# A change to a kernel

A Trainium2 kernel in raw Bass. Each change is traced through the code before it is run; then its result is given, and at the end why.

## The inputs

From the reference program:

~~~python
D_MODEL = 1024
BATCH = 1
SEQ = 256
DEPTH = 2
HEAD_DIM = 64
MIX_WIDTH = D_MODEL
MOBA_HEADS = 6
MLSTM_HEADS = 4
SWA_Q_HEADS = 6
SWA_KV_HEADS = 2
MOBA_WIDTH = MOBA_HEADS * HEAD_DIM
MLSTM_WIDTH = MLSTM_HEADS * HEAD_DIM
SWA_Q_WIDTH = SWA_Q_HEADS * HEAD_DIM
SWA_KV_WIDTH = SWA_KV_HEADS * HEAD_DIM
MOBA_BLOCK = 256
MOBA_TOPK = 3
MOBA_Q_CHUNK = 64
MLSTM_CHUNK = 64
CONV_WIDTH = 4
SWA_WINDOW = 128
ROPE_THETA = 10000.0
D_FF = 4 * D_MODEL
NORM_EPS = 1e-6
IN_SPLITS = (MOBA_WIDTH, MOBA_WIDTH, MOBA_WIDTH, SWA_Q_WIDTH, SWA_KV_WIDTH, SWA_KV_WIDTH, 2 * MLSTM_WIDTH, MLSTM_WIDTH, MLSTM_WIDTH, MLSTM_HEADS, MLSTM_HEADS)
IN_WIDTH = sum(IN_SPLITS)
GRID_W = 64
CTX_LEN = 256
N_Q_HEADS = 8
N_KV_HEADS = 2
GQA_GROUP = N_Q_HEADS // N_KV_HEADS
ATTN_WIDTH = N_Q_HEADS * HEAD_DIM
KV_WIDTH = N_KV_HEADS * HEAD_DIM
CONV_GROUPS = 4
CONV_WIDTH_2 = CONV_GROUPS * 64
CONV_K = 3
FOURIER_GROUPS = 4
FOURIER_GROUP_DIM = 64
N_BRANCHES = 3
D_FF_2 = 4 * D_MODEL
Q_BLOCK = 128
def setup_inputs(seed=0):
    out = dict(first_inputs(seed))
    for name, value in second_inputs(seed + 1).items():
        if name != "x":
            out[name + "_2"] = value
    return out
def setup_inputs(seed=0):
    import zlib
    import numpy as np
    out = dict(_drawn_inputs(seed))
    spreads = {}
    factors = {'conv_b': 4.109,
     'igate_b': 41.654,
     'mlstm_norm': 4.577,
     'moba_q_norm': 8.0,
     'moba_k_norm': 8.0,
     'swa_q_norm': 8.0,
     'swa_k_norm': 8.0,
     'swa_sinks': 3.645,
     'ctx_2': 8.0,
     'c_ctx_2': 3.045,
     'b_mod_2': 4.688,
     'g_norm1_2': 4.441,
     'g_norm2_2': 3.526,
     'g_q_2': 8.0,
     'g_k_2': 8.0}
    for name, (base, spread) in spreads.items():
        noise = np.random.default_rng([zlib.crc32(name.encode()), seed]).standard_normal(out[name].shape)
        drawn = base * np.exp(spread * noise) if base else spread * noise
        out[name] = __import__('jax').numpy.asarray(drawn.astype(out[name].dtype))
    for name, factor in factors.items():
        out[name] = (out[name] * factor).astype(out[name].dtype)
    return out
~~~

## The kernel

This version passes the check below. Parts that the changes do not touch are left out, as marked.

~~~python
from contextlib import ExitStack
import numpy as np
import concourse.bass as bass
from concourse import mybir
F32 = mybir.dt.float32
F32R = mybir.dt.float32r
ALU = mybir.AluOpType
ACT = mybir.ActivationFunctionType
AX_X = mybir.AxisListType.X
P = 128
D = 1024
KT = D // P
S = 256
NT = S // P
DEPTH = 2
DH = 64
FF = 4 * D
EPS = 1e-6
ISC = DH ** -0.5
# ... lines 20 to 32 left out
N_IN2 = B_G + 3 * D
QH, KVH = 8, 2
# ... lines 35 to 44 stand in the diff
N_F, N_Q, N_K, N_V = 0, 256, 768, 896
M_SH, M_SC, M_GT = (0, 24), (8, 32), (16, 40)
class Pass:
    def __init__(self, p):
# ... lines 49 to 55 stand in the diff
        self.src = 3 * DEPTH + 4 * p + mini
        self.norm = 2 * DEPTH + 2 * p + mini
        self.pow = 4 * DEPTH + 3 * p + 2 * mini
        self.mlp = DEPTH + p
# ... lines 60 to 104 left out
def build(nc, a, out):
    with ExitStack() as ctx:
        at = [16512]
        def sb(name, shape, dt=F32, where=None):
            size = 4 * int(np.prod(shape[1:]))
            offset = at[0] if where is None else where
            if where is None:
                at[0] += (size + 31) // 32 * 32
            return nc.alloc_sbuf_tensor_at(name, shape, dt, offset=offset)
        def sem(name):
            return ctx.enter_context(nc.semaphore(name))
        RAW = sb("RAW", [P, RAW_N, CW])
        HI = sb("HI", [P, HL_N, CW], F32R)
        LO = sb("LO", [P, HL_N, CW], F32R)
        X = sb("X", [P, NT, D])
        AH = sb("AH", [P, KT, S], F32R)
        AL = sb("AL", [P, KT, S], F32R)
        at_yn = at[0]
        YN = sb("YN", [P, NT, D])
        at_z = at[0]
# ... lines 125 to 132 left out
        PAR = sb("PAR", [P, 256])
        MOD = sb("MOD", [P, DEPTH, 48, 2])
        GN = sb("GN", [P, DEPTH, 4, DH])
        MN = sb("MN", [P, DEPTH, ML_H * DH])
        IFB = sb("IFB", [P, DEPTH, 2 * ML_H])
# ... lines 138 to 144 stand in the diff
        RS = sb("RS", [P, 64])
        NHALF = sb("NHALF", [P, 64])
# ... lines 147 to 177 left out
        DG = sb("DG", [P, NT, ML_H, P], F32, at_ptm)
        SG = sb("SG", [P, 4, S], F32, at_ptm)
# ... lines 180 to 186 stand in the diff
        A12 = sb("A12", [P, 2, 2, S], F32, at_yn)
        YA = sb("YA", [P, NT, 512], F32, at_yn + 4096)
        UB = sb("UB", [P, 3, 2, S], F32, at_pm)
        TM = sb("TM", [P, 2, 512], F32, at_pt)
# ... lines 191 to 193 left out
        CTX = sb("CTX", [P, NT, D])
# ... lines 195 to 198 left out
        GTB = sb("GTB", [P, D])
# ... lines 200 to 207 left out
        PS = ctx.enter_context(nc.psum_tensor("PS", [P, 8, 512], F32))
        s_cst = sem("constants_loaded")
        s_xin = sem("x_loaded")
        s_raw = [sem(f"raw_loaded_{i}") for i in range(RAW_N)]
        s_hi = sem("chunk_high_done")
        s_lo = sem("chunk_split_done")
# ... lines 214 to 222 stand in the diff
        s_cs = sem("silu_c")
        s_av = sem("act_chain")
# ... lines 225 to 228 left out
        s_src = sem("transpose_source")
        s_tp = sem("transposed")
        s_thi = sem("activation_high")
        s_tlo = sem("activation_low")
# ... lines 233 to 236 left out
        s_qtc = sem("qk_transposed_copied")
        s_s = sem("scores")
        s_sm = sem("scores_masked")
        s_nb = sem("row_max")
        s_e = sem("exp_done")
        s_pt = sem("probs_transposed")
        s_pe = sem("probs_copied")
        s_o = sem("head_output")
        s_oe = sem("head_output_copied")
# ... lines 246 to 275 left out
        s_scl = sem("norm_scales")
# ... lines 277 to 300 left out
        def tiled(w, l, r, kt, c, n):
            return w[l, r:r + kt * P, c:c + n].rearrange("(a p) n -> p a n", p=P)
        def mlp_chunks(up, down, l):
            for i in range(4):
# ... lines 305 to 307 left out
                for j in (2 * i, 2 * i + 1):
                    for h in range(2):
                        yield tiled(down, l, 512 * j, 4, 512 * h, 512), 4, 512
# ... lines 311 to 318 stand in the diff
            for c in (C_LQK, C_LQK + 256):
# ... lines 320 to 327 stand in the diff
        def chunks2(q):
# ... lines 329 to 334 stand in the diff
            yield tiled(w, l, 0, KT, B_K, 256), KT, 256
            for j in range(6):
                yield from halves(w, l, B_G + 512 * j)
            for name in ("w_conv_out_2", "w_four_out_2"):
# ... lines 339 to 349 stand in the diff
        @block.sync
        def _(sp):
            sp.dma_start(X[:, :, :], a["x"][0].rearrange("(t p) d -> p t d", p=P)).then_inc(s_xin, 16)
            def load(c, k, src, kt, n):
                sp.wait_ge(s_lo, c + 1)
# ... lines 355 to 375 stand in the diff
                    load(c, c, src, kt, n)
            sp.wait_ge(s_out, 16)
        @block.gpsimd
        def _(pool):
# ... lines 380 to 389 left out
            pool.wait_ge(s_src, 3 * DEPTH - 1)
# ... lines 391 to 399 left out
        def _(act):
            def cast(dst, src):
                return nc.scalar.copy(dst, src)
            chain = [0]
            def link(ins):
                chain[0] += 1
                ins.then_inc(s_av, 1)
                act.wait_ge(s_av, chain[0])
            n_cst = [0]
            def const(dst, src):
# ... lines 410 to 415 stand in the diff
            const(PR0[72:80, :], a["c_ctx_2"].rearrange("(k p) -> k p", p=P))
            const(PR0[80:112, :], a["conv_w"].rearrange("l j (k p) -> (l j k) p", p=P))
            const(PR0[112:120, :], a["conv_b"].rearrange("l (k p) -> (l k) p", p=P))
# ... lines 419 to 430 left out
            assert n_cst[0] == N_CONST
            act.wait_ge(s_par, 1)
            cast(PAR[:, 0:120], PS[:, 6, 0:120])
# ... lines 434 to 439 stand in the diff
                n = chunk_words(k)
                cast(HI[:, k % HL_N, 0:n], RAW[:, k % RAW_N, 0:n]).then_inc(s_hi, 1)
            def ahead(c):
                if c + SPLIT_LEAD < NCH:
                    split(c + SPLIT_LEAD, c + SPLIT_LEAD)
# ... lines 445 to 448 left out
            def high(n, scale=None, shift=None, steps=range(4)):
                for s in steps:
                    act.wait_ge(s_tp, n + s - steps[0] + 1)
                    dst = AH[:, 2 * s:2 * s + 2, :].rearrange("p a n -> p (a n)")
                    if scale is None:
                        cast(dst, PS[:, 6 + s % 2, :]).then_inc(s_thi, 1)
# ... lines 455 to 461 left out
                    cast(dst, TMP[:, s % 2, :]).then_inc(s_thi, 1)
            def copy_group(pair, c, dst, n):
                act.wait_ge(s_used, c + 1 + HL_N)
# ... lines 465 to 471 stand in the diff
                        if j < 4:
                            act.wait_ge(s_used, c + 8 * i + j + 1 + HL_N)
                            nc.scalar.activation(RL[:, j % 2, :], PS[:, 4 + (u + j) % 2, :], ACT.Relu).then_inc(s_rl, 1)
                            act.wait_ge(s_rl, 16 * q + 4 * i + j + 1)
                            nc.scalar.activation(HIDH[:, j // 2, 2 * (j % 2):2 * (j % 2) + 2, :].rearrange("p a n -> p (a n)"),
                                                 RL[:, j % 2, :], ACT.Square).then_inc(s_hh, 1)
# ... lines 478 to 490 stand in the diff
                        copy_group(k // 2 % 2, c0 + k, Z[:, :, 512 * (k // 2):512 * (k // 2) + 512], 512)
                    if k == 3:
                        act.wait_ge(s_gfree, g0 + 4)
                        nc.scalar.activation(QK[:, :, 0:12, :].rearrange("p t h d -> p t (h d)"),
                                             Z[:, :, 0:768], ACT.Square)
                    if k == 6:
                        copy_group(1, c0 + k, Z[:, :, 1536:1792], 256)
                        act.wait_ge(s_gfree, g0 + 6)
                        nc.scalar.activation(QK[:, :, 12:NQK, :].rearrange("p t h d -> p t (h d)"),
                                             Z[:, :, C_SQ:C_SV], ACT.Square).then_inc(s_sq, 1)
                    if k in (7, 8):
                        act.wait_ge(s_used, c0 + k + 1 + HL_N)
                        j = k - 7
                        cast(XP[:, 2 * j:2 * j + 2, 3:3 + S],
                             PS[:, 4 + j, :].rearrange("p (a n) -> p a n", a=2)).then_inc(s_ufree, 1)
                    if k == 10:
                        copy_group(0, c0 + k, Z[:, :, Z_LV:Z_GATE], 512)
                        act.wait_ge(s_gfree, g0 + 7)
# ... lines 509 to 526 left out
                def head_out(h):
                    act.wait_ge(s_o, h0 + h + 1 + 2)
                    col = DH * h if h < MOBA_H else DH * (h + ML_H)
                    cast(YN[:, :, col:col + DH],
                         PS[:, 4 + h % 2, 0:128].rearrange("p (t d) -> p t d", t=2)).then_inc(s_oe, 1)
# ... lines 532 to 548 left out
                for j in range(3):
                    last = cast(PTM[:, j, :, :].rearrange("p a n -> p (a n)"), PS[:, 3 + j, :])
                last.then_inc(s_mtc, 1)
                nc.scalar.activation(Z[:, :, Z_LO:Z_GATE], Z[:, :, Z_LO:Z_GATE], ACT.Sigmoid).then_inc(s_so, 1)
# ... lines 553 to 566 stand in the diff
            def keys_out(qk, j, ctx):
                act.wait_ge(s_qt2, j + 1)
                cast(KTB[:, :, S * ctx:S * ctx + S],
                     PS[:, 6, :].rearrange("p (a n) -> p a n", a=2)).then_inc(s_qc2, 1)
            def gate_rows(n):
                act.wait_ge(s_gt, n + 1)
# ... lines 573 to 579 stand in the diff
                    high(q.t - 4, *norm_scale(q, 0, 1))
                    ahead(c0 - 1)
                    copy_group(1, c0 - 1, ZN[:, :, N_K:1024], 256)
                    act.wait_ge(s_gfree, q.g + 2)
# ... lines 584 to 588 left out
                    cast(QK2[:, :, 11, :], QK2[:, :, 8, :]).then_inc(s_qw2, 1)
                    keys_out(q.qk - 1, 3 * (q.qk - 1), 1)
                else:
# ... lines 592 to 597 stand in the diff
                    if k < 3:
                        act.wait_ge(s_used, c0 + k + 1 + HL_N)
                        cast(UB[:, k, :, :].rearrange("p a n -> p (a n)"), PS[:, 4 + (q.u + k) % 2, :]).then_inc(s_ufree, 1)
# ... lines 601 to 604 left out
                    if k == 6:
                        copy_group(0, c0 + k, ZN[:, :, N_K:1024], 256)
                        act.wait_ge(s_gfree, g0 + 3 + 2)
# ... lines 608 to 614 left out
                    if k == 7:
                        act.wait_ge(s_fy, q.p + 1)
                        cast(YF[:, :, :].rearrange("p a n -> p (a n)"), PS[:, 6, :]).then_inc(s_fyc, 1)
                    if k >= 8 and k % 2 == 0:
                        j = k // 2 - 4
                        act.wait_ge(s_used, c0 + k + 1 + HL_N)
# ... lines 621 to 623 left out
                    if k == 9:
                        act.wait_ge(s_qk2, q.qk + 1)
                        cast(QK2[:, :, 10, :], QK2[:, :, 9, :])
                        cast(QK2[:, :, 11, :], QK2[:, :, 8, :]).then_inc(s_qw2, 1)
# ... lines 628 to 632 left out
                    for v in units(k):
# ... lines 634 to 640 left out
                        if v >= 4:
                            h, t = divmod(v - 4, 2)
                            act.wait_ge(s_o2, q.att + v - 4 + 1 + 2)
                            cast(YA[:, t, DH * h:DH * h + DH], PS[:, 2 + v % 2, 0:DH]).then_inc(s_oe2, 1)
                act.wait_ge(s_yc, q.p + 1)
                act.wait_ge(s_fyc, q.p + 1)
                act.wait_ge(s_used, c0 + 19 + HL_N)
                cast(AH[:, 0:2, :], YC[:, :, :])
                cast(AH[:, 2:4, :], YF[:, :, :]).then_inc(s_yh, 1)
                high(q.t + 4, steps=(2, 3))
                for k in range(19, 23):
# ... lines 652 to 664 stand in the diff
        @block.vector
        def _(dve):
            chain = [0]
            def link(ins):
                chain[0] += 1
# ... lines 670 to 684 stand in the diff
                tt(LO[:, k % HL_N, 0:n], RAW[:, k % RAW_N, 0:n], HI[:, k % HL_N, 0:n].bitcast(F32),
                   ALU.subtract).then_inc(s_lo, 1)
            def ahead(c):
                if c + SPLIT_LEAD < NCH:
                    split(c + SPLIT_LEAD, c + SPLIT_LEAD)
            def norm(n, m, src):
                dve.wait_ge(s_ss, n + 1)
                ts(MS[:, 0:2], SSQ[:, :], 1.0 / D, EPS, ALU.mult, ALU.add).then_inc(s_ms, 1)
# ... lines 693 to 695 left out
                last.then_inc(s_src, 1)
            def low(n, scaled, steps=range(4)):
                for s in steps:
                    dve.wait_ge(s_thi, n + s - steps[0] + 1)
                    full = TMP[:, s % 2, :] if scaled else PS[:, 6 + s % 2, :]
                    tt(AL[:, 2 * s:2 * s + 2, :].rearrange("p a n -> p (a n)"), full,
                       AH[:, 2 * s:2 * s + 2, :].rearrange("p a n -> p (a n)").bitcast(F32),
                       ALU.subtract).then_inc(s_tlo, 1)
            def add_group(c, half, res=X, gate=None, g=None):
                dve.wait_ge(s_used, c + 1 + HL_N)
                cols = slice(512 * half, 512 * half + 512)
                src = [PS[:, 2 * half + t, :] for t in range(NT)]
                if gate is not None:
                    dve.wait_ge(s_gfree, g + 2)
                    for t in range(NT):
                        last = tt(TM[:, t, :], src[t], gate[:, cols], ALU.mult)
                    link(last)
                    src = [TM[:, t, :] for t in range(NT)]
# ... lines 714 to 720 stand in the diff
                        if j < 4:
                            cols = 2 * (j % 2)
                            hid = HIDH[:, j // 2, cols:cols + 2, :].rearrange("p a n -> p (a n)")
                            dve.wait_ge(s_rl, 16 * q + 4 * i + j + 1)
                            stt(U2[:, j % 2, :], PS[:, 4 + (u + j) % 2, :], 0.0, RL[:, j % 2, :], ALU.max,
                                ALU.mult).then_inc(s_ufree, 1)
                            dve.wait_ge(s_ufree, u + 4 * i + j + 1 + 2)
# ... lines 728 to 741 stand in the diff
                    ahead(c0 + k)
                    if k == 7:
# ... lines 744 to 746 left out
                        ts(MS[:, 0:2 * NQK], MS[:, 0:2 * NQK], 1.0 / DH, EPS, ALU.mult, ALU.add).then_inc(s_ms, 1)
# ... lines 748 to 865 left out
                ts(MS[:, 0:8], MS[:, 0:8], 1.0 / DH, EPS, ALU.mult, ALU.add).then_inc(s_ms, 1)
                dve.wait_ge(s_rs, 4 * l + 3)
                link(tt(hm, hm, RS[:, 0:8].rearrange("p (t h) -> p t h", t=NT).unsqueeze(3)
                        .to_broadcast((P, NT, ML_H, DH)), ALU.mult))
# ... lines 870 to 897 stand in the diff
                w = NT * (10 - h1)
                link(nc.vector.tensor_reduce(MS[:, 0:w].rearrange("p (t h) -> p t h", t=NT), QK2[:, :, h1:10, :],
                                             AX_X, ALU.add))
                ts(MS[:, 0:w], MS[:, 0:w], 1.0 / DH, EPS, ALU.mult, ALU.add).then_inc(s_ms, 1)
            def head_norm(q, m, h1, signal):
# ... lines 903 to 912 left out
                last.then_inc(s_qk2, 1) if signal else link(last)
            def gate_diagonals(q, n, factor):
                gt = MOD[:, q.layer, M_GT[n]:M_GT[n] + 8, q.stream]
                last = stt(DGB[:, :, :], gt.unsqueeze(2).to_broadcast((P, 8, P)), factor,
# ... lines 917 to 924 stand in the diff
                    head_squares(q, q.qk - 1, 8)
# ... lines 926 to 931 stand in the diff
                        dve.wait_ge(s_ufree, q.u + 3 + 2)
                        link(tt(CXP[:, :, 1:1 + S], UB[:, 1, :, :], UB[:, 2, :, :], ALU.mult))
# ... lines 934 to 978 left out
                last.then_inc(s_src, 1)
                low(q.t + 4, False, (2, 3))
                for k in range(19, 23):
                    b, halfs = ((0, (0, 1)), (1, (0, 1)), (2, (0,)), (2, (1,)))[k - 19]
                    ahead(c0 + k)
                    for half in halfs:
                        if b < 2 and half == 0:
                            dve.wait_ge(s_bg, 2 * q.p + b + 1)
                        else:
                            dve.wait_ge(s_used, c0 + k + 1 + HL_N)
# ... lines 989 to 993 left out
                        last.then_inc(s_gfree, 1)
                        if b > 0:
                            dve.wait_ge(s_gfree, g0 + 9 + 2 * b + half + 1 + 2)
                            for t in range(NT):
                                last = tt(M2[:, t, cols], M2[:, t, cols], TM[:, t, :], ALU.add)
                            if b == 2 and half == 1:
                                last.then_inc(s_src, 1)
                            else:
                                link(last)
# ... lines 1003 to 1028 stand in the diff
                    pe.wait_ge(s_tlo, n + s + 1)
                    for k in range(2):
                        for t in range(NT):
# ... lines 1032 to 1038 stand in the diff
                hi = HI[:, k % HL_N, 0:kt * n].rearrange("p (a n) -> p a n", a=kt)
                lo = LO[:, k % HL_N, 0:kt * n].rearrange("p (a n) -> p a n", a=kt)
                return hi, lo
            def tokens_out(c, k, bank, kt, n, ah, al, first, last):
                arrived(c)
                hi, lo = slot(k, kt, n)
                for t in range(NT):
                    o = PS[:, bank + t, 0:n]
                    for j in range(kt):
                        th, tl = ah[:, j, 128 * t:128 * t + 128], al[:, j, 128 * t:128 * t + 128]
                        mm(o, th, hi[:, j, :], start=first and j == 0, stop=False)
                        mm(o, th, lo[:, j, :], start=False, stop=False)
                        ins = mm(o, tl, hi[:, j, :], start=False, stop=last and j == kt - 1)
                ins.then_inc(s_used, 1)
            def features_out(c, k, bank, ah, al):
                arrived(c)
                hi, lo = slot(k, KT, 256)
# ... lines 1056 to 1062 left out
                ins.then_inc(s_used, 1)
            def group(g, c, k, n=512):
                pe.wait_ge(s_gfree, g + 1)
                for h in range(2):
# ... lines 1067 to 1088 stand in the diff
                tokens_out(c0 + 6, 6, 2, KT, 256, AH, AL, True, True)
                for j in range(2):
                    pe.wait_ge(s_ufree, u0 + j + 1)
                    features_out(c0 + 7 + j, 7 + j, 4 + j, AH, AL)
                group(g0 + 4, c0 + 9, 9)
                pe.wait_ge(s_gfree, g0 + 6)
                tokens_out(c0 + LAST1, LAST1, 2, KT, 8, AH, AL, True, True)
                pe.wait_ge(s_qsw, l + 1)
                for j in range(6):
                    pe.wait_ge(s_qtc, 6 * l + j + 1)
                    for k in range(2 if j < 5 else 1):
                        for t in range(NT):
# ... lines 1101 to 1105 left out
                pe.wait_ge(s_qtc, 6 * l + 6 + 2)
                pe.wait_ge(s_gfree, g0 + 6 + 2)
                pe.wait_ge(s_ufree, u0 + 2 + 2)
                def scores(h):
# ... lines 1110 to 1116 left out
                    pe.wait_ge(s_sm, h0 + h + 1)
                    mm(PS[:, h % 2, 0:128], q[:, 0:128], k[:, 0:128], start=True, stop=True)
                    mm(PS[:, h % 2, 128:384], q[:, 128:256], k, start=True, stop=True).then_inc(s_s, 1)
                def turn(h):
                    pe.wait_ge(s_e, h0 + h + 1)
                    pe.wait_ge(s_pe, h0 + h + 1)
# ... lines 1123 to 1151 left out
                pe.wait_ge(s_oe, h0 + 12 + 2)
# ... lines 1153 to 1166 left out
                for h in range(ML_H):
                    o0, o1 = PS[:, 6, 65 * h:65 * h + 65], PS[:, 7, 65 * h:65 * h + 65]
                    mm(o0, PTM[:, 0, h, :], V65[:, 0, h, :], start=True, stop=True)
# ... lines 1170 to 1192 stand in the diff
                    for k in range(2):
                        for t in range(NT):
# ... lines 1195 to 1198 left out
            def gate_rows(n):
                pe.wait_ge(s_dgb, n + 1)
                for j in range(2):
                    last = mm(PS[:, 6 + j, :], ONES, DGB[:, 4 * j:4 * j + 4, :].rearrange("p k n -> p (k n)"),
# ... lines 1203 to 1217 stand in the diff
                pe.wait_ge(s_gfree, g0 + 1)
                tokens_out(c0 + 3, c0 + 3, 0, KT, 256, AH, AL, True, True)
                pe.wait_ge(s_gfree, g0 + 2)
                for h in range(2):
                    half_group(c0 + 4 + h, c0 + 4 + h, 1, h)
                pe.wait_ge(s_gfree, g0 + 3)
# ... lines 1224 to 1231 left out
                for k in range(7, 19):
                    if k % 2:
                        pe.wait_ge(s_gfree, g0 + 3 + (k - 7) // 2 + 2)
# ... lines 1235 to 1248 left out
                    for v in units(k):
# ... lines 1250 to 1263 left out
                        if v >= 4:
# ... lines 1265 to 1267 left out
                            for j in range(n // 128):
                                last = mm(PS[:, 2 + v % 2, 0:DH], PTS[:, v % 2, 128 * j:128 * j + 128],
# ... lines 1270 to 1276 stand in the diff
                    arrived(c)
                    hi, lo = slot(c, 2, D)
                    for half in range(2):
                        pe.wait_ge(s_gfree, g0 + 9 + 2 * b + half + (2 if b == 0 and half == 0 else 1))
# ... lines 1281 to 1287 left out
                        last.then_inc(s_used if half else s_bg, 1)
                for half in range(2):
# ... lines 1290 to 1306 stand in the diff
          "w_four_out_2", "w_attn_out_2", "w_o_2", "w_ff1_2", "w_ff2_2"]
def kernel(**inputs):
# ... lines 1309 to 1311 left out
    arrays, args = {}, {}
    for name in INPUTS:
        v = np.ascontiguousarray(inputs[name])
        arrays[f"in_{name}"] = v
        args[name] = nc.dram_tensor(f"in_{name}", v.shape, mybir.dt.from_np(v.dtype), kind="ExternalInput").ap()
# ... lines 1317 to 1322 stand in the diff
~~~

## The check

Each version is built for the chip and then run in the instruction-level simulator with its race detector on. The run must end, and the outputs must be finite and agree with the reference within bounds. A version can fail by a data race, a semaphore race, a deadlock, NaN or inf, wrong values, a read of memory that it has not written, or a refusal by the build. The simulator fills memory that was never written with NaN and refuses most reads of bytes that still belong to an earlier tile.

## Change 1, to the kernel above

~~~diff
--- before.py
+++ after.py
@@ -35,10 +35,11 @@
 RAW_N, HL_N = 2, 4
 CW = 2048
 SPLIT_LEAD = 3
-CH1 = 48
+MODC = 4
+CH1 = 60
 GR1 = 10
 UC1 = 18
-LAST1 = 11
+LAST1 = MODC + 11
 CH2 = 59
 GR2 = 19
 UC2 = 19
@@ -49,7 +50,12 @@
         self.p, self.layer, self.stream = p, (0, 0, 1)[p], (1, 0, 0)[p]
         mini = p == 2
         self.mini = mini
-        self.c = CH1 * DEPTH + CH2 * p + mini
+        self.c = CH1 * DEPTH + (CH2 + 3 * MODC) * p + mini
+        self.mod = 0 if mini else MODC
+        self.mg = 12 + 6 * p
+        m = self.mod
+        self.c_in, self.c_br, self.c_o, self.c_mlp = (self.c + m, self.c + m + 19, self.c + 2 * m + 23,
+                                                      self.c + 3 * m + 27)
         self.g = GR1 * DEPTH + GR2 * p + mini
         self.u = UC1 * DEPTH + UC2 * p
         self.t = 12 * DEPTH + 14 * p + 4 * mini
@@ -138,7 +144,10 @@
         SK = sb("SK", [P, DEPTH, SWA_H])
         NSK = sb("NSK", [P, DEPTH, SWA_H])
         GQ2 = sb("GQ2", [P, DEPTH, 2, DH])
-        CS = sb("CS", [P, KT, 2])
+        CS = sb("CS", [P, 2, KT])
+        C4 = sb("C4", [P, KT, 4], F32R)
+        ROWS = sb("ROWS", [P, 512])
+        SEL = sb("SEL", [4, 2])
         SGC = sb("SGC", [P, 16])
         SSQ = sb("SSQ", [P, 2])
         MS = sb("MS", [P, 64])
@@ -180,7 +189,6 @@
         SO = sb("SO", [P, NT, ML_H * DH], F32, at_ptm)
         HIDH = sb("HIDH", [P, 2, 4, S], F32R, at_z)
         HIDL = sb("HIDL", [P, 2, 4, S], F32R, at_z + 8192)
-        WM = sb("WM", [P, 2, CW], F32, at_z + 16384)
         GA = sb("GA", [P, NT, 3 * D], F32, at_z)
         ZN = sb("ZN", [P, NT, 1024], F32, at_z + 24576)
         M2 = sb("M2", [P, NT, D], F32, at_z + 24576)
@@ -214,9 +222,11 @@
         s_used = sem("chunk_used")
         s_gfree = sem("group_evacuated")
         s_ufree = sem("ubank_evacuated")
-        s_mod = [sem(f"wmod_loaded_{i}") for i in range(2)]
-        s_modu = sem("wmod_used")
+        s_mrow = sem("mod_rows_copied")
+        s_mcol = sem("mod_columns")
         s_modc = sem("mod_copied")
+        s_c4 = sem("silu_c_split")
+        s_sel = sem("selector_loaded")
         s_init = sem("pool_constants")
         s_par = sem("params_transposed")
         s_parc = sem("params_copied")
@@ -311,8 +321,12 @@
         def halves(w, l, c):
             for h in range(2):
                 yield tiled(w, l, 512 * h, 4, c, 512), 4, 512
+        def mod_chunks(l, g):
+            for j in (g, g + 1):
+                yield from halves(a["w_mod_2"], l, 512 * j)
         def chunks1(l):
             w = a["w_in"]
+            yield from mod_chunks(0, 6 * l)
             for c in (0, 512, 1024):
                 yield from halves(w, l, c)
             yield tiled(w, l, 0, KT, 1536, 256), KT, 256
@@ -320,8 +334,10 @@
                 yield tiled(w, l, 0, KT, c, 256), KT, 256
             yield from halves(w, l, C_LV)
             yield tiled(w, l, 0, KT, C_GATE, 8), KT, 8
+            yield from mod_chunks(0, 6 * l + 2)
             for c in (0, 512):
                 yield from halves(a["w_out"], l, c)
+            yield from mod_chunks(0, 6 * l + 4)
             yield from mlp_chunks(a["w_up"], a["w_down"], l)
         def chunk_words(k):
             return KT * 8 if k < CH1 * DEPTH and k % CH1 == LAST1 else CW
@@ -329,6 +345,8 @@
             w, l = a["w_in_2"], q.layer
             if q.mini:
                 yield tiled(w, l, 0, KT, B_K, 256), KT, 256
+            if q.mod:
+                yield from mod_chunks(1, 6 * q.p)
             for c in (0, 256, 512, B_F):
                 yield tiled(w, l, 0, KT, c, 256), KT, 256
             yield from halves(w, l, B_Q)
@@ -339,11 +357,15 @@
                 yield tiled(a[name], l, 0, 2, 0, D), 2, D
             for j in range(2):
                 yield tiled(a["w_attn_out_2"], l, 0, 4, 512 * j, 512), 4, 512
+            if q.mod:
+                yield from mod_chunks(1, 6 * q.p + 2)
             for j in range(2):
                 yield from halves(a["w_o_2"], l, 512 * j)
+            if q.mod:
+                yield from mod_chunks(1, 6 * q.p + 4)
             yield from mlp_chunks(a["w_ff1_2"], a["w_ff2_2"], l)
-        NCH = CH1 * DEPTH + CH2 * 3 + 1
         LP = PASSES[-1]
+        NCH = LP.c + CH2
         def units(k):
             return range(2 * (k - 10), 2 * (k - 10) + (4 if k == 18 else 2)) if k >= 10 else ()
         block = ctx.enter_context(nc.Block())
@@ -355,21 +377,11 @@
                 dst = RAW[:, k % RAW_N, 0:kt * n].rearrange("p (a n) -> p a n", a=kt)
                 sp.dma_start(dst, src).then_inc(s_raw[k % RAW_N], 16)
             for l in range(DEPTH):
-                m = 0
                 for k, (src, kt, n) in enumerate(chunks1(l)):
                     load(CH1 * l + k, k, src, kt, n)
-                    if l == DEPTH - 1 and k == 16:
+                    if l == DEPTH - 1 and k == 24:
                         sp.wait_ge(s_src, 3 * l + 2)
                         sp.dma_start(CTX[:, :, :], a["ctx_2"][0].rearrange("(t p) d -> p t d", p=P)).then_inc(s_ctx, 16)
-                    if k >= 16:
-                        i, j = divmod(k - 16, 8)
-                        if j in (1, 3, 4, 5, 6, 7):
-                            if m == 0:
-                                sp.wait_ge(s_src, 3 * l + 2)
-                            sp.wait_ge(s_modu, 24 * l + m + 1)
-                            sp.dma_start(WM[:, m % 2, :].rearrange("p (a n) -> p a n", a=KT),
-                                         tiled(a["w_mod_2"], l, 0, KT, 256 * m, 256)).then_inc(s_mod[m % 2], 16)
-                            m += 1
             for q in PASSES:
                 for k, (src, kt, n) in enumerate(chunks2(q)):
                     c = q.c - q.mini + k
@@ -410,6 +422,7 @@
                 act.dma_start(dst, src).then_inc(s_cst, 16)
                 n_cst[0] += 1
             const(CT[:, :], a["constants"])
+            const(SEL[:, :], a["selector"])
             for name, row, n in (("ln1", 0, 16), ("ln2", 16, 16), ("g_norm1_2", 32, 16), ("g_norm2_2", 48, 16)):
                 const(PR0[row:row + n, :], a[name].rearrange("l (k p) -> (l k) p", p=P))
             const(PR0[64:72, :], a["c_2"].rearrange("l (k p) -> (l k) p", p=P))
@@ -434,6 +447,8 @@
             cast(PAR[:, 128:236], PS[:, 7, 0:108]).then_inc(s_parc, 1)
             act.wait_ge(s_parc, 1)
             nc.scalar.activation(SGC[:, :], PAR[:, 64:80], ACT.Sigmoid).then_inc(s_cs, 1)
+            act.wait_ge(s_cs, 2)
+            cast(C4[:, :, 0:2], CS[:, :, :].rearrange("p s k -> p k s")).then_inc(s_c4, 1)
             def split(c, k):
                 act.wait_ge(s_raw[k % RAW_N], 16 * (c // RAW_N + 1))
                 act.wait_ge(s_used, c + 1)
@@ -465,7 +480,15 @@
                 for t in range(NT):
                     last = cast(dst[:, t, :], PS[:, 2 * pair + t, 0:n])
                 last.then_inc(s_gfree, 1)
-            def mlp(q, c, u, ahead):
+            def modulation(g, c):
+                for j in range(MODC):
+                    ahead(c + j)
+                    if j % 2:
+                        act.wait_ge(s_used, c + j + 1 + HL_N)
+                        if g + j // 2 > 0:
+                            act.wait_ge(s_mcol, g + j // 2)
+                        cast(ROWS[0:4, :], PS[0:4, 4 + j // 2, :]).then_inc(s_mrow, 1)
+            def mlp(q, c, u):
                 for i in range(4):
                     for j in range(8):
                         ahead(c + 8 * i + j)
@@ -478,13 +501,14 @@
             for c in range(SPLIT_LEAD):
                 split(c, c)
             for l in range(DEPTH):
-                c0, g0, u0, t0, h0 = CH1 * l, GR1 * l, UC1 * l, 3 * l, 12 * l
+                c0, g0, u0, t0, h0 = CH1 * l + MODC, GR1 * l, UC1 * l, 3 * l, 12 * l
                 if l == 0:
                     act.wait_ge(s_xin, 16)
                 else:
                     act.wait_ge(s_gfree, g0 + 2)
                 sum_squares(X)
                 high(4 * t0, lambda k: PAR[:, 8 * l + k:8 * l + k + 1])
+                modulation(6 * l, c0 - MODC)
                 for k in range(12):
                     ahead(c0 + k)
                     if k in (1, 3, 5):
@@ -553,14 +577,15 @@
                 act.wait_ge(s_h, l + 1)
                 nc.scalar.activation(CV[:, 0:2, :], HM[:, :, :], ACT.Square).then_inc(s_hsq, 1)
                 high(4 * t0 + 4)
+                modulation(6 * l + 2, c0 + 12)
                 for k in range(12, 16):
-                    ahead(c0 + k)
+                    ahead(c0 + MODC + k)
                 act.wait_ge(s_gfree, g0 + 8 + 2)
                 sum_squares(X)
                 high(4 * t0 + 8, lambda k: PAR[:, 16 + 8 * l + k:17 + 8 * l + k])
-                mlp(l, c0 + 16, u0 + 2, ahead)
+                modulation(6 * l + 4, c0 + MODC + 16)
+                mlp(l, c0 + 2 * MODC + 16, u0 + 2)
             act.wait_ge(s_ctx, 16)
-            act.wait_ge(s_scl, 1)
             def norm_scale(q, n, stream):
                 return (lambda k: SCL[:, q.layer, n, k, stream:stream + 1],
                         lambda k: MOD[:, q.layer, M_SH[n] + k, stream:stream + 1])
@@ -573,7 +598,8 @@
                 cast(GTB[:, 0:512], PS[:, 6, :])
                 cast(GTB[:, 512:1024], PS[:, 7, :]).then_inc(s_gtc, 1)
             for q in PASSES:
-                c0, g0, R = q.c, q.g, CTX if q.stream else X
+                c0, g0, R = q.c_in, q.g, CTX if q.stream else X
+                act.wait_ge(s_scl, q.layer + 1)
                 if q.mini:
                     act.wait_ge(s_gfree, q.g - 1 + 2)
                     sum_squares(CTX)
@@ -592,6 +618,8 @@
                     act.wait_ge(s_gfree, q.g + 2)
                 sum_squares(R)
                 high(q.t, *norm_scale(q, 0, q.stream))
+                if q.mod:
+                    modulation(q.mg, q.c)
                 qt0 = 3 * q.p + (1 if q.mini else 0)
                 for k in range(19):
                     ahead(c0 + k)
@@ -652,13 +680,17 @@
                     ahead(c0 + k)
                 high(q.t + 6)
                 gate_rows(2 * q.p)
-                for k in range(23, 27):
-                    ahead(c0 + k)
+                if q.mod:
+                    modulation(q.mg + 2, q.c_br + 4)
+                for k in range(4):
+                    ahead(q.c_o + k)
                 act.wait_ge(s_gfree, g0 + 17 + 2)
                 sum_squares(R)
                 high(q.t + 10, *norm_scale(q, 1, q.stream))
                 gate_rows(2 * q.p + 1)
-                mlp(q.mlp, c0 + 27, q.u + 3, ahead)
+                if q.mod:
+                    modulation(q.mg + 4, q.c_o + 4)
+                mlp(q.mlp, q.c_mlp, q.u + 3)
             act.wait_ge(s_gfree, LP.g + GR2 + 2)
             act.dma_start(out[0].rearrange("(t p) d -> p t d", p=P), X[:, :, :]).then_inc(s_out, 16)
             act.wait_ge(s_out, 16)
@@ -670,15 +702,16 @@
                 ins.then_inc(s_dv, 1)
                 dve.wait_ge(s_dv, chain[0])
             tt, ts, stt = nc.vector.tensor_tensor, nc.vector.tensor_scalar, nc.vector.scalar_tensor_tensor
-            for s, n in ((s_lo, RAW_N), (s_used, HL_N), (s_gfree, 2), (s_ufree, 2), (s_tlo, 2), (s_modu, 2),
-                         (s_modc, 1), (s_qtc, 2), (s_sm, 2), (s_pt, 2), (s_pe, 2), (s_o, 2), (s_oe, 2),
+            for s, n in ((s_lo, RAW_N), (s_used, HL_N), (s_gfree, 2), (s_ufree, 2), (s_tlo, 2), (s_qtc, 2), (s_sm, 2), (s_pt, 2), (s_pe, 2), (s_o, 2), (s_oe, 2),
                          (s_qc2, 2), (s_e2, 2), (s_t2, 2), (s_p2, 2), (s_o2, 2), (s_oe2, 2)):
                 dve.sem_inc(s, n)
             dve.wait_ge(s_cst, 16 * N_CONST)
             link(ts(NSK[:, :, :], SK[:, :, :], -1.0, None, ALU.mult))
             dve.wait_ge(s_cs, 1)
-            tt(CS[:, :, :].rearrange("p k s -> p s k"), PAR[:, 64:80].rearrange("p (s k) -> p s k", s=2),
-               SGC[:, :].rearrange("p (s k) -> p s k", s=2), ALU.mult).then_inc(s_cs, 1)
+            tt(CS[:, :, :].rearrange("p s k -> p (s k)"), PAR[:, 64:80], SGC[:, :], ALU.mult).then_inc(s_cs, 1)
+            dve.wait_ge(s_c4, 1)
+            tt(C4[:, :, 2:4], CS[:, :, :].rearrange("p s k -> p k s"), C4[:, :, 0:2].bitcast(F32),
+               ALU.subtract).then_inc(s_c4, 1)
             def split(c, k):
                 dve.wait_ge(s_hi, c + 1)
                 n = chunk_words(k)
@@ -714,7 +747,16 @@
                 for t in range(NT):
                     last = tt(res[:, t, cols], src[t], res[:, t, cols], ALU.add)
                 last.then_inc(s_gfree, 1)
-            def mlp(q, c, u, modulation=None):
+            def modulation(l, g, c):
+                for j in range(MODC):
+                    ahead(c + j)
+                for j in (g, g + 1):
+                    dve.wait_ge(s_mcol, j + 1)
+                    k = 4 * (j % 12)
+                    tt(MOD[:, l, k:k + 4, :], PS[:, 4 + j % 2, 0:8].rearrange("p (c s) -> p c s", s=2),
+                       PAR[:, 128 + 48 * l + k:132 + 48 * l + k].unsqueeze(2).to_broadcast((P, 4, 2)),
+                       ALU.add).then_inc(s_modc, 1)
+            def mlp(q, c, u):
                 for i in range(4):
                     for j in range(8):
                         ahead(c + 8 * i + j)
@@ -728,14 +770,13 @@
                             dve.wait_ge(s_hh, 16 * q + 4 * i + j + 1)
                             tt(HIDL[:, j // 2, cols:cols + 2, :].rearrange("p a n -> p (a n)"),
                                U2[:, j % 2, :], hid.bitcast(F32), ALU.subtract).then_inc(s_hl, 1)
-                    if modulation is not None:
-                        modulation(i)
             for c in range(SPLIT_LEAD):
                 split(c, c)
             for l in range(DEPTH):
-                c0, g0, u0, t0, h0 = CH1 * l, GR1 * l, UC1 * l, 3 * l, 12 * l
+                c0, g0, u0, t0, h0 = CH1 * l + MODC, GR1 * l, UC1 * l, 3 * l, 12 * l
                 norm(2 * l, 4 * l, X)
                 low(4 * t0, True)
+                modulation(0, 6 * l, c0 - MODC)
                 runs = ((QK[:, :, 0:12, :], Z[:, :, 0:768]), (QK[:, :, 12:NQK, :], Z[:, :, C_SQ:C_SV]))
                 runs = [(q, z.rearrange("p t (h d) -> p t h d", d=DH)) for q, z in runs]
                 for k in range(12):
@@ -870,28 +911,25 @@
                 tt(YN[:, :, MOBA_H * DH:(MOBA_H + ML_H) * DH], HM[:, :, :],
                    MN[:, l:l + 1, :].to_broadcast((P, NT, ML_H * DH)), ALU.mult).then_inc(s_src, 1)
                 low(4 * t0 + 4, False)
+                modulation(0, 6 * l + 2, c0 + 12)
                 for k in range(12, 16):
-                    ahead(c0 + k)
+                    ahead(c0 + MODC + k)
                     if k % 2:
-                        add_group(c0 + k, (k - 12) // 2)
+                        add_group(c0 + MODC + k, (k - 12) // 2)
                 norm(2 * l + 1, 4 * l + 3, X)
                 low(4 * t0 + 8, True)
-                def modulation(i):
-                    dve.wait_ge(s_modu, 24 * l + 6 * i + 6 + 2)
-                    tt(MOD[:, l, 12 * i:12 * i + 12, :], PS[:, 6, 0:24].rearrange("p (c s) -> p c s", s=2),
-                       PAR[:, 128 + 48 * l + 12 * i:140 + 48 * l + 12 * i].unsqueeze(2).to_broadcast((P, 12, 2)),
-                       ALU.add).then_inc(s_modc, 1)
-                mlp(l, c0 + 16, u0 + 2, modulation)
+                modulation(0, 6 * l + 4, c0 + MODC + 16)
+                mlp(l, c0 + 2 * MODC + 16, u0 + 2)
                 for half in range(2):
-                    add_group(c0 + 46 + half, half)
-            dve.wait_ge(s_modc, 4 * DEPTH + 1)
-            for l in range(DEPTH):
+                    add_group(c0 + 2 * MODC + 46 + half, half)
+            def norm_scales(l):
+                dve.wait_ge(s_modc, 12 * l + 12)
                 for n in range(2):
                     g = PAR[:, 32 + 16 * n + 8 * l:40 + 16 * n + 8 * l].unsqueeze(2).to_broadcast((P, KT, 2))
                     stt(SCL[:, l, n, :, :], MOD[:, l, M_SC[n]:M_SC[n] + 8, :], 1.0, g, ALU.add, ALU.mult)
-                last = ts(GQ2[:, l, 0, :], GQ2[:, l, 0, :], ISC, None, ALU.mult)
-            link(last)
-            nc.vector.engine_nop().then_inc(s_scl, 1)
+                ts(GQ2[:, l, 0, :], GQ2[:, l, 0, :], ISC, None, ALU.mult).then_inc(s_scl, 1)
+                dve.wait_ge(s_scl, l + 1)
+            norm_scales(0)
             dve.wait_ge(s_pad, 1)
             def head_squares(q, n, h1):
                 dve.wait_ge(s_sq2, n + 1)
@@ -917,8 +955,9 @@
                            IDM.unsqueeze(1).to_broadcast((P, 8, P)), ALU.mult, ALU.mult)
                 last.then_inc(s_dgb, 1)
             for q in PASSES:
-                c0, g0, R = q.c, q.g, CTX if q.stream else X
+                c0, g0, R = q.c_in, q.g, CTX if q.stream else X
                 if q.mini:
+                    norm_scales(1)
                     norm(q.norm - 1, q.pow - 2, CTX)
                     low(q.t - 4, True)
                     ahead(c0 - 1)
@@ -926,6 +965,8 @@
                     head_norm(q, q.pow - 1, 8, True)
                 norm(q.norm, q.pow, R)
                 low(q.t, True)
+                if q.mod:
+                    modulation(1, q.mg, q.c)
                 for k in range(19):
                     ahead(c0 + k)
                     if k == 3:
@@ -1003,26 +1044,30 @@
                 dve.wait_ge(s_src, q.src + 3)
                 gate_diagonals(q, 0, 0.5)
                 low(q.t + 6, False)
+                if q.mod:
+                    modulation(1, q.mg + 2, q.c_br + 4)
                 dve.wait_ge(s_gtc, 2 * q.p + 1)
-                for k in range(23, 27):
-                    ahead(c0 + k)
-                    if k % 2 == 0:
-                        add_group(c0 + k, (k - 23) // 2, R, GTB, g0 + 15 + (k - 23) // 2)
+                for k in range(4):
+                    ahead(q.c_o + k)
+                    if k % 2:
+                        add_group(q.c_o + k, k // 2, R, GTB, g0 + 15 + k // 2)
                 norm(q.norm + 1, q.pow + 2, R)
                 dve.wait_ge(s_gfree, g0 + 17 + 2)
                 gate_diagonals(q, 1, 1.0)
                 low(q.t + 10, True)
-                mlp(q.mlp, c0 + 27, q.u + 3)
+                if q.mod:
+                    modulation(1, q.mg + 4, q.c_o + 4)
+                mlp(q.mlp, q.c_mlp, q.u + 3)
                 dve.wait_ge(s_gtc, 2 * q.p + 2)
                 for half in range(2):
-                    add_group(c0 + 57 + half, half, R, GTB, g0 + 17 + half)
+                    add_group(q.c_mlp + 30 + half, half, R, GTB, g0 + 17 + half)
         @block.tensor
         def _(pe):
             mm = nc.tensor.matmul
             pe.wait_ge(s_cst, 16 * N_CONST)
             nc.tensor.transpose(PS[:, 6, 0:120], PR0[0:120, :], IDM[0:120, 0:120])
             nc.tensor.transpose(PS[:, 7, 0:108], PR1[0:108, :], IDM[0:108, 0:108]).then_inc(s_par, 1)
-            pe.wait_ge(s_cs, 2)
+            pe.wait_ge(s_c4, 2)
             def transposes(source, n, src, steps=range(4)):
                 pe.wait_ge(s_src, source + 1)
                 for s in range(len(steps)):
@@ -1032,7 +1077,9 @@
                             last = nc.tensor.transpose(PS[:, 6 + s % 2, 256 * k + 128 * t:256 * k + 128 * t + 128],
                                                        src[:, t, 128 * (2 * s + k):128 * (2 * s + k) + 128], IDM)
                     last.then_inc(s_tp, 1)
-                pe.wait_ge(s_tlo, n + len(steps) + 2)
+                return n + len(steps)
+            def split_done(steps):
+                pe.wait_ge(s_tlo, steps + 2)
             def arrived(c):
                 pe.wait_ge(s_lo, c + 1 + RAW_N)
             def slot(k, kt, n):
@@ -1067,22 +1114,38 @@
                     half_group(c + h, k + h, g % 2, h, n)
             def half_group(c, k, pair, h, n=512):
                 tokens_out(c, k, 2 * pair, 4, n, AH[:, 4 * h:4 * h + 4, :], AL[:, 4 * h:4 * h + 4, :], h == 0, h == 1)
-            def mlp(q, c, u, modulation=lambda i, m: None):
+            def modulation(g, c, u, ts):
+                pe.wait_ge(s_ufree, u + 2)
+                for j in range(MODC):
+                    arrived(c + j)
+                    hi, lo = slot(c + j, 4, 512)
+                    for k in range(4):
+                        w = C4[:, 4 * (j % 2) + k:4 * (j % 2) + k + 1, :].to_broadcast((P, 32, 4))
+                        mm(PS[:, 4 + j // 2, :], w, hi[:, k, :], start=j % 2 == 0 and k == 0, stop=False)
+                        last = mm(PS[:, 4 + j // 2, :], w, lo[:, k, :], start=False, stop=j % 2 == 1 and k == 3)
+                    last.then_inc(s_used, 1)
+                for j in range(2):
+                    pe.wait_ge(s_mrow, g + j + 1)
+                    for k in range(4):
+                        last = mm(PS[:, 4 + j, 2 * k:2 * k + 2], ROWS[0:4, 128 * k:128 * k + 128], SEL[:, :],
+                                  start=True, stop=True)
+                    last.then_inc(s_mcol, 1)
+                split_done(ts)
+                pe.wait_ge(s_modc, g + 2)
+            def mlp(q, c, u):
                 for i in range(4):
                     for j in range(4):
                         pe.wait_ge(s_ufree, u + 4 * i + j + 1)
                         features_out(c + 8 * i + j, c + 8 * i + j, 4 + (u + j) % 2, AH, AL)
-                        if j % 2:
-                            modulation(i, j // 2)
                     for j in range(4):
                         b = j // 2
                         pe.wait_ge(s_hl, 16 * q + 4 * i + 2 * b + 2)
                         tokens_out(c + 8 * i + 4 + j, c + 8 * i + 4 + j, 2 * (j % 2), 4, 512, HIDH[:, b, :, :],
                                    HIDL[:, b, :, :], i == 0 and b == 0, i == 3 and b == 1)
-                        modulation(i, 2 + j)
             for l in range(DEPTH):
-                c0, g0, u0, t0, h0 = CH1 * l, GR1 * l, UC1 * l, 3 * l, 12 * l
-                transposes(t0, 4 * t0, YN)
+                c0, g0, u0, t0, h0 = CH1 * l + MODC, GR1 * l, UC1 * l, 3 * l, 12 * l
+                ts = transposes(t0, 4 * t0, YN)
+                modulation(6 * l, c0 - MODC, u0, ts)
                 for j in range(3):
                     group(g0 + j, c0 + 2 * j, 2 * j)
                 pe.wait_ge(s_gfree, g0 + 4)
@@ -1170,23 +1233,14 @@
                     mm(o1, PTM[:, 1, h, :], V65[:, 0, h, :], start=True, stop=False)
                     last = mm(o1, PTM[:, 2, h, :], V65[:, 1, h, :], start=False, stop=True)
                 last.then_inc(s_mo, 1)
-                transposes(t0 + 1, 4 * t0 + 4, YN)
+                ts = transposes(t0 + 1, 4 * t0 + 4, YN)
+                modulation(6 * l + 2, c0 + 12, u0 + 2, ts)
                 for j in range(2):
-                    group(g0 + 6 + j, c0 + 12 + 2 * j, 12 + 2 * j)
-                transposes(t0 + 2, 4 * t0 + 8, YN)
+                    group(g0 + 6 + j, c0 + MODC + 12 + 2 * j, 12 + 2 * j)
+                ts = transposes(t0 + 2, 4 * t0 + 8, YN)
+                modulation(6 * l + 4, c0 + MODC + 16, u0 + 2, ts)
                 pe.wait_ge(s_gfree, g0 + 8 + 2)
-                def modulation(i, m):
-                    if m == 0:
-                        pe.wait_ge(s_modc, 4 * l + i + 1)
-                    pe.wait_ge(s_mod[m % 2], 16 * (12 * l + 3 * i + m // 2 + 1))
-                    w = WM[:, m % 2, :].rearrange("p (a n) -> p a n", a=KT)
-                    for b in range(2):
-                        o = 4 * m + 2 * b
-                        for k in range(KT):
-                            last = mm(PS[:, 6, o:o + 2], w[:, k, 128 * b:128 * b + 128], CS[:, k, :],
-                                      start=k == 0, stop=k == KT - 1)
-                    last.then_inc(s_modu, 1)
-                mlp(l, c0 + 16, u0 + 2, modulation)
+                mlp(l, c0 + 2 * MODC + 16, u0 + 2)
             def turn_heads(n, steps):
                 for j, (h, bank) in enumerate(steps):
                     pe.wait_ge(s_qc2, n + j + (2 if len(steps) == 1 or j == 2 else 1))
@@ -1203,15 +1257,18 @@
                               start=True, stop=True)
                 last.then_inc(s_gt, 1)
             for q in PASSES:
-                c0, g0 = q.c, q.g
+                c0, g0 = q.c_in, q.g
                 qt0 = 3 * q.p + (1 if q.mini else 0)
                 if q.mini:
-                    transposes(q.src - 1, q.t - 4, YN)
+                    split_done(transposes(q.src - 1, q.t - 4, YN))
                     pe.wait_ge(s_gfree, g0 - 1 + 2)
                     tokens_out(c0 - 1, c0 - 1, 2, KT, 256, AH, AL, True, True)
                     pe.wait_ge(s_qw2, q.qk)
                     turn_heads(qt0 - 1, ((8, 6),))
-                transposes(q.src, q.t, YN)
+                ts = transposes(q.src, q.t, YN)
+                if q.mod:
+                    modulation(q.mg, q.c, q.u, ts)
+                split_done(ts)
                 for k in range(3):
                     pe.wait_ge(s_ufree, q.u + k + 1)
                     features_out(c0 + k, c0 + k, 4 + (q.u + k) % 2, AH, AL)
@@ -1270,7 +1327,7 @@
                                           VB[:, j + 2 * q.stream, DH * (h // 4):DH * (h // 4) + DH],
                                           start=j == 0, stop=j == n // 128 - 1)
                             last.then_inc(s_o2, 1)
-                transposes(q.src + 1, q.t + 4, YA, (2, 3))
+                split_done(transposes(q.src + 1, q.t + 4, YA, (2, 3)))
                 pe.wait_ge(s_yl, q.p + 1)
                 for b in range(2):
                     c = c0 + 19 + b
@@ -1290,17 +1347,23 @@
                     pe.wait_ge(s_gfree, g0 + 13 + half + 1)
                     c = c0 + 21 + half
                     tokens_out(c, c, 2 * half, 4, 512, AH[:, 4:8, :], AL[:, 4:8, :], True, True)
-                transposes(q.src + 2, q.t + 6, M2)
+                ts = transposes(q.src + 2, q.t + 6, M2)
+                if q.mod:
+                    modulation(q.mg + 2, q.c_br + 4, q.u + 3, ts)
+                split_done(ts)
                 gate_rows(2 * q.p)
                 for half in range(2):
                     pe.wait_ge(s_gfree, g0 + 15 + half + 1)
                     for h in range(2):
-                        half_group(c0 + 23 + 2 * half + h, c0 + 23 + 2 * half + h, half, h)
-                transposes(q.src + 3, q.t + 10, YN)
+                        half_group(q.c_o + 2 * half + h, q.c_o + 2 * half + h, half, h)
+                ts = transposes(q.src + 3, q.t + 10, YN)
+                if q.mod:
+                    modulation(q.mg + 4, q.c_o + 4, q.u + 3, ts)
+                split_done(ts)
                 gate_rows(2 * q.p + 1)
                 pe.wait_ge(s_gfree, g0 + 17 + 2)
-                mlp(q.mlp, c0 + 27, q.u + 3)
-N_CONST = 21
+                mlp(q.mlp, q.c_mlp, q.u + 3)
+N_CONST = 22
 INPUTS = ["x", "ln1", "w_in", "conv_w", "conv_b", "igate_b", "fgate_b", "mlstm_norm", "moba_q_norm", "moba_k_norm",
           "swa_q_norm", "swa_k_norm", "swa_sinks", "w_out", "ln2", "w_up", "w_down", "c_2", "ctx_2", "c_ctx_2",
           "w_mod_2", "b_mod_2", "g_norm1_2", "g_norm2_2", "w_in_2", "w_conv_2", "g_q_2", "g_k_2", "w_conv_out_2",
@@ -1317,6 +1380,9 @@
     table = shape_constants()
     arrays["constants"] = table
     args["constants"] = nc.dram_tensor("constants", table.shape, F32, kind="ExternalInput").ap()
+    pairs = np.tile(np.eye(2, dtype=np.float32), (2, 1))
+    arrays["selector"] = pairs
+    args["selector"] = nc.dram_tensor("selector", pairs.shape, F32, kind="ExternalInput").ap()
     out = nc.dram_tensor("out", (1, S, D), F32, kind="ExternalOutput").ap()
     build(nc, args, out)
     return run_bass_kernel_spmd(nc, [arrays], core_ids=[0]).results[0]["out"]
~~~

### Trace

**Step 1, the diff in order.**
- Constants: MODC=4, CH1 48→60, LAST1 11→15.
- Pass: new c with stride 71, plus mod, mg, c_in, c_br, c_o, c_mlp.
- Buffers: CS reshaped; C4, ROWS, SEL added; the WM overlay removed.
- Semaphores: s_mod and s_modu removed; s_mrow, s_mcol, s_c4, s_sel added.
- Chunk generators: mod_chunks adds 4 chunks at three places per layer of block one and per full pass.
- NCH becomes LP.c+CH2. SP loses the WM loads, and the CTX load moves to k==24.
- ACT: the SEL constant, the C4 high part, modulation() row copies, shifted chunk bases, per-layer s_scl waits.
- DVE: the C4 low part, modulation() into MOD, norm_scales(l), the o-projection `k % 2`, shifted bases.
- PE: a wait on s_c4, split_done separated from transposes, modulation() in banks 4 and 5, shifted bases.
- Host: the selector array, N_CONST 21→22.

**Step 2, chunk counts.** chunks1 yields 4 mod, 6 for columns 0..1535, 1 for 1536, 2 features, 2 for C_LV, then the gate chunk. The gate's absolute index is 4+6+1+2+2 = 15, which is LAST1, and `chunk_words` gives it KT*8 words. After it come 4 mod, 4 w_out, 4 mod and 32 mlp, so 16+12+32 = 60 = CH1. Passes start at 120, 191 and 263 (mini chunk 262), and NCH = 263+59 = 322. The loads number 120+71+71+60 = 322, so the totals agree.

**Step 3, slots.** Bases 0, 60, and c0 = 4, 64 are all multiples of 4, so a relative k such as `group(g0 + 4, c0 + 9, 9)` selects the same HI/LO slot as the absolute index. The second block passes absolute indices. The slot arithmetic holds.

**Step 4, setup of C4.** DVE multiplies PAR by SGC after s_cs 1 and raises s_cs to 2; ACT waits `act.wait_ge(s_cs, 2)` and writes columns 0:2; DVE waits s_c4 1 and writes 2:4; PE waits `pe.wait_ge(s_c4, 2)`. Is SEL loaded before PE reads it? `const` increments s_cst and PE waits 16*22, one constant more than before. Both producers precede PE's reads.

**Step 5, modulation, g=0, c=0.** PE waits s_ufree 2, which the initial 2 meets. Chunks 0 and 1 fill bank 4, chunks 2 and 3 bank 5, with one s_used each. ACT at j=1 waits s_used 0+1+1+4 = 6, meaning chunks 0 and 1 are done, and copies bank 4 to ROWS. PE waits s_mrow 1, writes bank 4 columns 0:8, and raises s_mcol to 1. ACT at j=3 waits s_used 8 and `act.wait_ge(s_mcol, 1)` before it overwrites ROWS. DVE reads bank 4 after s_mcol 1 and bank 5 after s_mcol 2, then PE waits s_modc 2. Could ACT's read of bank 4 meet PE's bank 5 writes? They are different banks, which the Trainium skill states run clean. SEL stacks two identities, so high and low rows of each vector are summed.

**Step 6, stationary operand.** C4 is broadcast to 32×4 = 128 columns with partitions in dim 0, giving 128 output rows of a 512-column bank. ROWS[0:4] against SEL[4,2] contracts 4 partitions from partition 0. TensorE reads SBUF and writes PSUM in both. The Trainium skill does not say anything against a zero step in a later dim.

**Step 7, space.** C4 takes 128 bytes, ROWS 2048, SEL 32 after rounding; CS stays 64. Growth is 2208 bytes per partition. The total cannot be formed from the printed lines.

**Step 8, block one after the first modulation, l=0, c0=4.** PE consumes three groups at c0..c0+5 (absolute 4..9), `tokens_out(c0 + 6, 6, ...)` (10), features at c0+7 and c0+8 (11, 12), and group(g0+4, c0+9, 9) (13, 14). The next line is unchanged: `tokens_out(c0 + LAST1, LAST1, 2, KT, 8, AH, AL, True, True)`. Its c0 now carries MODC, and LAST1 carries MODC as well. Does that name chunk 15? It gives 4+15 = 19, while the gate chunk is 15. The slot argument, 15 % 4 = 3, is still right, but the first argument feeds `arrived(c)`.

**Step 9, the wait by numbers.** `pe.wait_ge(s_lo, c + 1 + RAW_N)` with c=19 asks for 22. s_lo starts at 2 through `dve.sem_inc`, so 20 splits are required, chunk 19 included. DVE's split(19) waits s_hi 20. ACT's split(19) waits `act.wait_ge(s_used, c + 1)`, which is 20. s_used starts at 4 and has received 4 (modulation) + 6 + 1 + 2 + 2 = 15 increments, so it stands at 19. The sixteenth comes only from the tokens_out that is blocked. Could another increment of s_used arrive? All printed increments are on PE, whose stream is in order and stopped here; DVE's seed is already counted. The cycle is PE → s_lo → s_hi → s_used → PE, on every schedule.

**Step 10, can the numbers shift?** The PE loop sets `c0 = CH1 * l + MODC` and no printed line resets it before this call. The omitted lines inside this loop stand after the call. ACT and DVE run `for k in range(12): ahead(c0 + k)`, reaching at most split(4+11+3 = 18) before their next phase, so chunk 19 is not even requested until the modulation that follows the head work. That is a second obstacle to the same wait.

**Step 11, remaining places.** The second block's c_in, c_br, c_o and c_mlp for p=0 are 124, 143, 151 and 159; 159+32 = 191, the next pass base. For mini, c_mlp = 263+27 = 290 and 290+32 = 322. DVE's `k % 2` in the o-projection waits for both halves of a group. norm_scales(1) waits s_modc 24, supplied by passes 0 and 1 with mg 12 and 18. Removing the s_tlo wait from transposes is offset by split_done in modulation or after it.

**Step 12, weighing.** The one certain fault is the doubled MODC in the gate chunk's wait, met in the first layer after 15 chunks. The modulation before it is ordered by s_used, s_mrow, s_mcol and s_modc. A refusal over space stays open only because the total is not printed. The forecast is a deadlock: PE waits for chunk 19's split while that split waits for chunk 15 to be used.

Verdict before the run: it deadlocks (chance of passing: 3 in 100).

### Result

The version was refused by the build.

~~~text
AssertionError: matmul: the stationary operand (lhsT) lowers to [[32, 128], [0, 32], [1, 4]], which must be a [K, M] pattern with exactly one free dimension (got 3 dims including the partition dim); slice or rearrange lhsT so its free dims merge (the compiler back end: "RHS AP can only have one free dimension")
  line 1387, in kernel: build(nc, args, out)
  line 1064, in build: @block.tensor
  line 1148, in _: modulation(6 * l, c0 - MODC, u0, ts)
  line 1124, in modulation: mm(PS[:, 4 + j // 2, :], w, hi[:, k, :], start=j % 2 == 0 and k == 0, stop=False)
~~~

## Trying a fix

The build refuses `w` because `to_broadcast((P, 32, 4))` gives the stationary operand free dims [0, 32] and [1, 4], which cannot merge. Only rows 0:4 are copied to `ROWS`, so the plain four-column slice, written to `PS[0:4, ...]`, suffices without storing copies. Two hidden waits also need repair. As step 8 found, `c0 + LAST1` counts MODC twice, 19 for 15; a relative LAST1, with MODC added in `chunk_words`, serves every c0-based use. In passes 0 and 1 ACT enters `gate_rows` and waits `s_gt` before its second and third `modulation`, while PE runs `modulation` first, waiting for `s_mrow` from ACT. ACT must take PE's order at both places.

~~~diff
--- before.py
+++ after.py
@@ -40,5 +40,5 @@
 GR1 = 10
 UC1 = 18
-LAST1 = MODC + 11
+LAST1 = 11
 CH2 = 59
 GR2 = 19
@@ -341,5 +341,5 @@
             yield from mlp_chunks(a["w_up"], a["w_down"], l)
         def chunk_words(k):
-            return KT * 8 if k < CH1 * DEPTH and k % CH1 == LAST1 else CW
+            return KT * 8 if k < CH1 * DEPTH and k % CH1 == MODC + LAST1 else CW
         def chunks2(q):
             w, l = a["w_in_2"], q.layer
@@ -680,7 +680,7 @@
                     ahead(c0 + k)
                 high(q.t + 6)
-                gate_rows(2 * q.p)
                 if q.mod:
                     modulation(q.mg + 2, q.c_br + 4)
+                gate_rows(2 * q.p)
                 for k in range(4):
                     ahead(q.c_o + k)
@@ -688,7 +688,7 @@
                 sum_squares(R)
                 high(q.t + 10, *norm_scale(q, 1, q.stream))
-                gate_rows(2 * q.p + 1)
                 if q.mod:
                     modulation(q.mg + 4, q.c_o + 4)
+                gate_rows(2 * q.p + 1)
                 mlp(q.mlp, q.c_mlp, q.u + 3)
             act.wait_ge(s_gfree, LP.g + GR2 + 2)
@@ -1121,7 +1121,7 @@
                     hi, lo = slot(c + j, 4, 512)
                     for k in range(4):
-                        w = C4[:, 4 * (j % 2) + k:4 * (j % 2) + k + 1, :].to_broadcast((P, 32, 4))
-                        mm(PS[:, 4 + j // 2, :], w, hi[:, k, :], start=j % 2 == 0 and k == 0, stop=False)
-                        last = mm(PS[:, 4 + j // 2, :], w, lo[:, k, :], start=False, stop=j % 2 == 1 and k == 3)
+                        w = C4[:, 4 * (j % 2) + k, :]
+                        mm(PS[0:4, 4 + j // 2, :], w, hi[:, k, :], start=j % 2 == 0 and k == 0, stop=False)
+                        last = mm(PS[0:4, 4 + j // 2, :], w, lo[:, k, :], start=False, stop=j % 2 == 1 and k == 3)
                     last.then_inc(s_used, 1)
                 for j in range(2):
~~~

The slice has one free dimension and covers all four rows that ACT reads. The gate chunk is again 15, and ACT supplies `s_mrow` before it waits for `s_gt`. No buffer grows. The new risk is that every printed float32r matmul used 128 stationary columns, so four may meet another build rule; left-out uses of LAST1 or of banks 4 and 5 could also matter. Those risks are moderate, and a pass is more likely than not. Chance of passing: 72 in 100.

The patched version passed the check.

The pass confirms the four-column operand and `PS[0:4, ...]`; nothing ran on a chip. The patch cures the refusal and gives up only the earlier place of `gate_rows` on ACT. No run tested the `LAST1` or order hunks alone, so the need for each rests on the printed waits and not on a run. "every c0-based use" partly guesses at left-out lines: the one printed use is `tokens_out(c0 + LAST1, LAST1, ...)`. Nothing printed remains to mend.

## Why change 1 failed

The deciding rule comes from the build's message: a stationary operand is a [K, M] pattern whose free dimensions merge into one. Here the outer dimension, of count 32, merges only if its step is the inner count times the inner step, 4 × 1 = 4, and the broadcast gives it step 0. Before the change the operand was `w[:, k, 128 * b:128 * b + 128]`, one run of 128 elements, so the rule was met.

On a chip. The build refuses this version, so no program exists and nothing reaches a chip.

The trace in hindsight. Step 6 went wrong. It let a zero step in a later dimension pass because nothing it knew spoke against one. It multiplied 32×4 into 128 columns and never asked whether the two dimensions merge into one.

The second fault, in steps 8 to 10, recounts correctly for the first layer; no run shows it alone. The patched version sets `LAST1 = 11` and lacks it. A refusal by the build comes before any deadlock, so step 12, which kept a refusal open over space alone, ranked wrongly.

Step 11 missed a further cycle, which lies in the order of ACT's calls in the full passes. It matched the chunk bases of the second block but did not compare the order of `gate_rows` and `modulation` on ACT and PE. No run shows this fault alone either.

To carry over. When a change builds a matmul's stationary operand from a view with more than one free dimension, such as a broadcast, write its [step, count] pairs and check that the free dimensions merge into one. Do this before tracing semaphores, since in raw Bass a refusal at the build precedes every deadlock.
